# A change to a kernel

A Trainium2 kernel in Tile. Each change is traced through the code before it is run; then its result is given, and at the end why.

## The inputs

From the reference program:

~~~python
D_MODEL = 1024
BATCH = 1
SEQ = 512
DEPTH = 2
EPS = 1e-6
HG_HEADS = 4
HG_HEAD_DIM = 128
HG_DIM = HG_HEADS * HG_HEAD_DIM
GLA_HEADS = 4
GLA_DK = 64
GLA_DV = 128
GLA_KDIM = GLA_HEADS * GLA_DK
GLA_VDIM = GLA_HEADS * GLA_DV
GLA_RANK = 16
GLA_TAU = 16.0
LA_CHUNK = 64
NSA_HEADS = 8
NSA_KV_GROUPS = 2
NSA_REP = NSA_HEADS // NSA_KV_GROUPS
NSA_DH = 64
NSA_DIM = NSA_HEADS * NSA_DH
NSA_KV_DIM = NSA_KV_GROUPS * NSA_DH
CMP_STRIDE = 16
CMP_BLK = 2 * CMP_STRIDE
CMP_HID = 128
SLC_BLK = 64
N_SEL = 16
WIN = 512
Q_BLOCK = 128
ROPE_THETA = 500000.0
ROT_DIM = NSA_DH // 4
N_BRANCH = 3
FF_DIM = ((8 * D_MODEL // 3 + 255) // 256) * 256
IN_SPLITS = (HG_DIM, HG_DIM, HG_DIM, HG_DIM,
             GLA_KDIM, GLA_KDIM, GLA_VDIM, GLA_RANK, GLA_VDIM,
             NSA_DIM, NSA_KV_DIM, NSA_KV_DIM, NSA_KV_DIM, NSA_KV_DIM, NSA_KV_DIM, NSA_KV_DIM,
             3 * NSA_HEADS,
             N_BRANCH * D_MODEL)
IN_COLS = sum(IN_SPLITS)
_drawn_inputs = setup_inputs
def setup_inputs(seed: int = 0) -> dict:
    key = jax.random.key(seed)
    k = jax.random.split(key, 24)
    L, D = DEPTH, D_MODEL
    def nrm(kk, shape, scale):
        return jax.random.normal(kk, shape, jnp.float32) * scale
    def gain(kk, shape):
        return 1.0 + 0.02 * jax.random.normal(kk, shape, jnp.float32)
    return {
        'x': nrm(k[0], (BATCH, SEQ, D), 1.0),
        'norm1_g': gain(k[1], (L, D)),
        'w_in': nrm(k[2], (L, D, IN_COLS), D ** -0.5),
        'hg_lb': nrm(k[3], (L, HG_DIM), 0.5),
        'hg_norm_g': gain(k[4], (L, HG_DIM)),
        'gla_w2': nrm(k[5], (L, GLA_RANK, GLA_KDIM), GLA_RANK ** -0.5),
        'gla_b': nrm(k[6], (L, GLA_KDIM), 0.1),
        'gla_norm_g': gain(k[7], (L, GLA_VDIM)),
        'cmp_pos_k': nrm(k[8], (L, CMP_BLK, NSA_DH), 0.1),
        'cmp_pos_v': nrm(k[9], (L, CMP_BLK, NSA_DH), 0.1),
        'cmp_w1_k': nrm(k[10], (L, CMP_BLK * NSA_DH, CMP_HID), (CMP_BLK * NSA_DH) ** -0.5),
        'cmp_w2_k': nrm(k[11], (L, CMP_HID, NSA_DH), CMP_HID ** -0.5),
        'cmp_w1_v': nrm(k[12], (L, CMP_BLK * NSA_DH, CMP_HID), (CMP_BLK * NSA_DH) ** -0.5),
        'cmp_w2_v': nrm(k[13], (L, CMP_HID, NSA_DH), CMP_HID ** -0.5),
        'w_br_hg': nrm(k[14], (L, HG_DIM, D), HG_DIM ** -0.5),
        'w_br_gla': nrm(k[15], (L, GLA_VDIM, D), GLA_VDIM ** -0.5),
        'w_br_nsa': nrm(k[16], (L, NSA_DIM, D), NSA_DIM ** -0.5),
        'w_out': nrm(k[17], (L, D, D), D ** -0.5),
        'norm2_g': gain(k[18], (L, D)),
        'w_ffn_gate': nrm(k[19], (L, D, FF_DIM), D ** -0.5),
        'w_ffn_up': nrm(k[20], (L, D, FF_DIM), D ** -0.5),
        'w_ffn_down': nrm(k[21], (L, FF_DIM, D), FF_DIM ** -0.5),
        'final_norm_g': gain(k[22], (D,)),
    }
def setup_inputs(seed=0):
    import zlib
    import numpy as np
    out = dict(_drawn_inputs(seed))
    spreads = {}
    factors = {'hg_lb': 4.117,
     'hg_norm_g': 6.099,
     'gla_norm_g': 6.003,
     'cmp_pos_k': 45.945,
     'norm2_g': 2.836,
     'final_norm_g': 7.965,
     'cmp_pos_v': 5.005,
     'cmp_w1_k': 2.78,
     'cmp_w2_k': 2.839}
    for name, (base, spread) in spreads.items():
        noise = np.random.default_rng([zlib.crc32(name.encode()), seed]).standard_normal(out[name].shape)
        drawn = base * np.exp(spread * noise) if base else spread * noise
        out[name] = __import__('jax').numpy.asarray(drawn.astype(out[name].dtype))
    for name, factor in factors.items():
        out[name] = (out[name] * factor).astype(out[name].dtype)
    return out
~~~

## The kernel

This version passes the check below.

~~~python
from contextlib import ExitStack
import numpy as np
import concourse.bass as bass
import concourse.tile as tile
from concourse import mybir
F32 = mybir.dt.float32
F32R = mybir.dt.float32r
BF = mybir.dt.bfloat16
F16 = mybir.dt.float16
U8 = mybir.dt.uint8
AF = mybir.ActivationFunctionType
ALU = mybir.AluOpType
AX = mybir.AxisListType
MS = bass.MemoryType
P = 128
T = 512
NT = T // P
D = 1024
KD = D // P
DEPTH = 2
FF = 2816
NF = FF // P
EPS = 1e-6
LEVELS = (64, 32, 16, 8, 4, 2, 1)
NEG = -1e30
S14 = 2.0 ** 14
SPLITS = dict(hq=512, hf=512, hi=512, hog=512, gq=256, gk=256, gv=512, glr=16, gog=512,
              nq=512, nkc=128, nvc=128, nks=128, nvs=128, nkw=128, nvw=128, ngate=24, mgate=3072)
A_TILES = [("hq", 4), ("hf", 4), ("gk", 2), ("gq", 2), ("hog", 4), ("gog", 4), ("mgate", 24)]
N3 = 296
PIECES = {}
_at = 0
for _n, _c in A_TILES + [("hi", 4), ("gv", 4), ("n1", 4), ("n2", 4), ("wbr", 12), ("wout", 8),
                         ("gate", NF), ("up", NF), ("down", NF)]:
    PIECES[_n] = _at
    _at += _c
NPIECES = _at
SP = {}
_at = 0
for _n, _c in [("g1", 8), ("g2", 8), ("hgn", 4), ("glan", 4), ("glab", 2), ("posk", 16), ("posv", 16),
               ("l0", 4), ("l1", 4), ("w2k", 128), ("w2v", 64)]:
    SP[_n] = (_at, _c)
    _at += _c
NSP = _at
CF = {}
_at = 0
for _n, _c in [("ident", 128), ("causal", 128), ("cos", 32), ("sin", 32),
               ("cmpb", 128), ("cmp01", 128)]:
    CF[_n] = (_at, _c)
    _at += _c
NCF = _at
LAG1, LAG2 = 0, 0
PLAN = {"gla": (3, 1, 1, 1), "prep": (2,), "nsa": (2, 4, 6, 24)}
class Stream:
    def __init__(self, k, layer, first, per=8):
        self.k, self.layer, self.first, self.per = k, layer, first, per
        self.now, self.hl = -1, None
    def block(self, b):
        piece = b // self.per
        if piece != self.now:
            at = piece * self.per
            src = self.k.io["w"][self.layer, self.first + at // 8, :, at % 8 * P:at % 8 * P + self.per * P]
            self.now, self.hl = piece, self.k.weights(src, self.per * P)
        at = (b % self.per) * P
        return tuple(t[:, at:at + P] for t in self.hl)
class Kernel:
    def __init__(self, ctx, tc, io):
        self.tc, self.nc, self.io = tc, tc.nc, io
        self.cp = ctx.enter_context(tc.tile_pool(name="cp", bufs=1))
        self.sb = ctx.enter_context(tc.tile_pool(name="sb", bufs=1))
        self.pp = ctx.enter_context(tc.tile_pool(name="pp", bufs=1, space=MS.PSUM))
        self.dp = ctx.enter_context(tc.tile_pool(name="dp", bufs=1, space=MS.DRAM))
        self.uid = 0
        self.base = 0
        self.wcount = 0
        self.dense_last = None
        self.act_ins = []
        self.act_set = None
        self.act_name = None
        self.table("natural_log_exp_and_others")
    BUFS = dict(xt=1, xg=8, wraw=2, whi=2, wlo=2, y=16, nd=3, lq=8, ld=4, g=1, lr=2, w1=2, w2=2, w3=2,
                at=2, lv=2, v1=1, v2=1, v3=1, acc=1, rb=1, sc=1,
                mm=4, s=2, t=1, o=1)
    def name(self, tag):
        self.uid += 1
        return f"{tag}_{self.uid}"
    def st(self, tag, shape, dtype=F32):
        return self.sb.tile(shape, dtype, name=self.name(tag), tag=tag, bufs=self.BUFS.get(tag, 1))
    def pt(self, tag, shape, dtype=F32, label=""):
        return self.pp.tile(shape, dtype, name=self.name(tag + label), tag=tag, bufs=self.BUFS[tag])
    def hp(self, offset=6000):
        return self.tc.high_priority(offset=max(0, min(offset, self.tc.cur_priority - self.base)))
    def table(self, name):
        if name == self.act_name:
            return
        self.act_name = name
        ins = self.nc.scalar.preload_act_table_set(name)
        for i in self.act_ins:
            self.tc.add_manual_dep(ins.ins, i.name, mybir.DependencyInfo(
                mybir.DependencyClass.NoSync, mybir.DependencyReason.DATA), reason="table")
        self.act_ins = []
        self.act_set = ins.ins
    def act(self, out, in_, func, **kw):
        i = self.nc.scalar.activation(out, in_, func, **kw)
        if func not in (AF.Copy, AF.Identity, AF.Square):
            self.act_ins.append(i.ins)
            if self.act_set is not None:
                self.tc.add_manual_dep(i.ins, self.act_set.name, mybir.DependencyInfo(
                    mybir.DependencyClass.NoSync, mybir.DependencyReason.DATA), reason="table")
        return i
    def constants(self):
        nc, io = self.nc, self.io
        cf = self.cp.tile([P, NCF], F32, name="cf")
        nc.scalar.dma_start(cf, io["cf"])
        self.cf = {n: cf[:, a:a + c] for n, (a, c) in CF.items()}
        self.ident = self.cf["ident"]
        lm = self.cp.tile([P, 448], U8, name="lm")
        t = self.st("lq", [P, 448])
        nc.scalar.dma_start(t, io["lm"])
        nc.vector.tensor_copy(lm, t)
        self.lmask = lm.rearrange("p (l c) -> p l c", l=7)
        self.imask = self.cp.tile([P, P], U8, name="imask")
        nc.vector.tensor_copy(self.imask, self.ident)
        self.ident_b = self.cp.tile([P, P], BF, name="ident_b")
        nc.vector.tensor_copy(self.ident_b, self.ident)
        self.ident_h = self.cp.tile([P, P], F16, name="ident_h")
        nc.vector.tensor_copy(self.ident_h, self.ident)
        self.causal = self.cp.tile([P, P], BF, name="causal")
        nc.vector.tensor_copy(self.causal, self.cf["causal"])
        self.ones = self.cp.tile([P, P], F32, name="ones")
        nc.vector.memset(self.ones, 1.0)
        self.rmask = self.cp.tile([P, T], BF, name="rmask")
        nc.vector.memset(self.rmask, 1.0)
        nc.vector.memset(self.rmask.rearrange("p (c m) -> p c m", m=64)[:, :, 0:1], 0.0)
        self.eps = self.cp.tile([P, 1], F32, name="eps")
        nc.vector.memset(self.eps, EPS)
        self.one = self.ones[:, 0:1]
        self.tiny = self.cp.tile([P, 1], F32, name="tiny")
        nc.vector.memset(self.tiny, 1e-36)
        self.gf = self.cp.tile([P, 8], F32, name="gf")
        nc.scalar.dma_start(self.gf, io["gf"])
    def weights(self, src, n):
        nc = self.nc
        with self.hp():
            raw, hi, lo = (self.st(t, [P, n], d) for t, d in (("wraw", F32), ("whi", F32R), ("wlo", F32R)))
            nc.sync.dma_start(raw, src)
            nc.scalar.activation(hi, raw, AF.Copy)
            eng = nc.gpsimd if False else nc.vector
            self.wcount += 1
            eng.tensor_tensor(lo, raw, hi.bitcast(F32), op=ALU.subtract)
        return hi, lo
    def mm3(self, out, a, b, start, stop):
        mm = self.nc.tensor.matmul
        first = mm(out, a[0], b[0], start=start, stop=False)
        mm(out, a[0], b[1], start=False, stop=False)
        last = mm(out, a[1], b[0], start=False, stop=stop)
        if self.dense_last is not None:
            self.tc.add_manual_dep(first.ins, self.dense_last.name, mybir.DependencyInfo(
                mybir.DependencyClass.NoSync, mybir.DependencyReason.DATA), reason="dense order")
        self.dense_last = last.ins
    def split(self, hi, lo, x, scale=None):
        nc = self.nc
        nc.scalar.activation(hi, x, AF.Copy)
        nc.vector.tensor_tensor(lo, x, hi.bitcast(F32), op=ALU.subtract)
    def dense(self, stream, b0, rhs, label=""):
        return self.dense_many([(stream, b0)], rhs, label)[0]
    def dense_many(self, what, rhs, label=""):
        ps = [self.pt("mm", [P, T], label=label) for _ in what]
        n = len(rhs)
        for k in range(n):
            for p, (stream, b0) in zip(ps, what):
                self.mm3(p, stream.block(b0 + k), rhs[k], k == 0, k == n - 1)
        return ps
    def dense_t(self, pieces, xg, width, label=""):
        ps = [self.pt("mm", [P, T], label=label) for _ in range(NT)]
        k = 0
        for hi, lo in pieces:
            n = hi.shape[1] // width
            ki = [(c, i) for c in range(n) for i in range(NT)]
            if k + n == KD:
                ki = [(c, i) for i in range(NT) for c in range(n)]
            for c, i in ki:
                w = tuple(t[:, c * width:(c + 1) * width] for t in (hi, lo))
                x = tuple(t[:, i * P:(i + 1) * P] for t in xg[k + c])
                self.mm3(ps[i][:, :width], x, w, k + c == 0, k + c == KD - 1)
            k += n
        return ps
    def norm(self, x, g, tokens):
        nc = self.nc
        acc = self.st("og", [P, T])
        xg = []
        for k in range(KD):
            sq = acc if k == 0 else self.st("ld", [P, T])
            nc.scalar.activation(sq, x[:, k], AF.Square)
            if k:
                nc.vector.tensor_tensor(acc, acc, sq, op=ALU.add)
            t = self.st("xg", [P, 2, T], F32R)
            nc.scalar.activation(t[:, 0], x[:, k], AF.Copy, scale=g[:, k:k + 1])
            nc.vector.scalar_tensor_tensor(t[:, 1], x[:, k], g[:, k:k + 1], t[:, 0].bitcast(F32),
                                           op0=ALU.mult, op1=ALU.subtract)
            xg.append((t[:, 0], t[:, 1]))
        rb, rs = self.rstd(acc, tokens)
        return xg, rb, rs
    def rstd(self, acc, tokens):
        nc = self.nc
        with self.hp():
            ss = self.pt("t", [P, T])
            nc.tensor.matmul(ss, self.ones, acc, start=True, stop=True)
            rb = self.st("rb", [P, T])
            self.act(rb, ss, AF.Ln, scale=1.0 / D, bias=self.eps)
            self.act(rb, rb, AF.Exp, scale=-0.5)
            rs = None
            if tokens:
                ss = self.pt("t", [P, NT])
                for i in range(NT):
                    nc.tensor.matmul(ss[:, i:i + 1], acc[:, i * P:(i + 1) * P], self.one, start=True, stop=True)
                rs = self.st("rs", [P, NT])
                self.act(rs, ss, AF.Ln, scale=1.0 / D, bias=self.eps)
                self.act(rs, rs, AF.Exp, scale=-0.5)
        return rb, rs
    def logsig(self, out, x):
        nc = self.nc
        t = self.st("ld", [P, T])
        nc.vector.scalar_tensor_tensor(t, x, -1.0, x, op0=ALU.mult, op1=ALU.min)
        self.act(t, t, AF.Exp)
        self.act(t, t, AF.Ln, bias=self.one)
        nc.vector.scalar_tensor_tensor(out, x, 0.0, t, op0=ALU.min, op1=ALU.subtract)
    def hg_gates(self, l, h, K, B, x):
        nc = self.nc
        self.logsig(B, x)
        nc.vector.tensor_tensor(K, B, x, op=ALU.subtract)
        if l == 0:
            self.act(K, K, AF.Exp)
            return
        self.act(K, K, AF.Exp, bias=self.l1m[:, h:h + 1])
        nc.vector.tensor_scalar(B, B, self.ldiff[:, h:h + 1], None, op0=ALU.add)
        t = self.st("ld", [P, T])
        nc.vector.scalar_tensor_tensor(t, B, -1.0, B, op0=ALU.mult, op1=ALU.min)
        self.act(t, t, AF.Exp)
        self.act(t, t, AF.Ln, bias=self.one)
        nc.vector.scalar_tensor_tensor(B, B, 0.0, t, op0=ALU.max, op1=ALU.add)
        nc.vector.tensor_scalar(B, B, self.llb[:, h:h + 1], None, op0=ALU.add)
    def fit(self, xs, junk=None):
        nc = self.nc
        n = len(xs)
        acc = self.st("fa", [P, n])
        for i, x in enumerate(xs):
            nc.scalar.activation(self.st("w3", list(x.shape), BF) if junk is None else junk, x, AF.Square, accum_out=acc[:, i:i + 1])
        ps = self.pt("t", [P, n])
        nc.tensor.matmul(ps, self.ones, acc, start=True, stop=True)
        s = self.st("fs", [P, n])
        self.act(s, ps, AF.Ln, scale=S14 ** -2, bias=self.tiny)
        self.act(s, s, AF.Exp, scale=-0.5)
        inv = self.st("fi", [P, 1])
        if n == 2:
            nc.vector.tensor_tensor(inv, s[:, 0:1], s[:, 1:2], op=ALU.mult)
            nc.vector.reciprocal(inv, inv)
        else:
            nc.vector.reciprocal(inv, s)
        return s, inv
    def silu_to(self, out, x, s):
        nc = self.nc
        t = self.st("ld", [P, T])
        self.gate(t, x)
        nc.vector.scalar_tensor_tensor(out, x, s, t, op0=ALU.mult, op1=ALU.mult)
    def scan(self, B):
        self.nc.vector.tensor_tensor_scan(B, self.rmask, B, 0.0, op0=ALU.mult, op1=ALU.add)
    def attend(self, Q, K, B, heads, V, kc, done):
        nc, tc = self.nc, self.tc
        mm = nc.tensor.matmul
        ATs = []
        for _ in heads:
            at = self.st("at", [P, NT, T])
            nc.gpsimd.memset(at[:, :, 0:P], 0.0)
            ATs.append(at)
        prod = self.st("ld", [P, T])
        nc.vector.scalar_tensor_tensor(prod, Q, kc, K, op0=ALU.mult, op1=ALU.mult)
        for (p0, p1, _), at in zip(heads, ATs):
            ps = self.pt("s", [P, T])
            mm(ps, self.ones[p0:p1], prod[p0:p1], start=True, stop=True)
            nc.vector.copy_predicated(at[:, :, 0:P], self.imask[:, None].to_broadcast([P, NT, P]),
                                      ps.rearrange("p (j c) -> p j c", j=NT))
        pss = {}
        for li, L in enumerate(LEVELS):
            def halves(t):
                v = t.rearrange("p (g m) -> p g m", m=2 * L)
                return v[:, :, 0:L], v[:, :, L:]
            W = self.st("ld", [P, T])
            (wk, wq), (bk, bq) = halves(W), halves(B)
            ref = bk[:, :, L - 1:L].to_broadcast([P, T // (2 * L), L])
            nc.vector.tensor_tensor(wk, ref, bk, op=ALU.subtract)
            if L == 64:
                self.act(wk, wk, AF.Exp)
                self.act(wq, bq, AF.Exp)
            else:
                nc.vector.tensor_tensor(wq, bq, ref, op=ALU.subtract)
                self.act(W, W, AF.Exp)
            nc.vector.scalar_tensor_tensor(wk, wk, kc, halves(K)[0], op0=ALU.mult, op1=ALU.mult)
            nc.vector.tensor_tensor(wq, wq, halves(Q)[1], op=ALU.mult)
            w1, w2 = (self.st(f"w{n}", [P, T], F16) for n in (1, 2))
            nc.scalar.activation(w1, W, AF.Copy)
            nc.vector.tensor_tensor(w2, W, w1, op=ALU.subtract)
            for n, ((p0, p1, _), at) in enumerate(zip(heads, ATs)):
                if li % 2 == 0:
                    pss[n] = self.pt("s", [P, 2, NT, 64])
                ps = pss[n][:, li % 2]
                for j in range(NT):
                    a, b = [], []
                    for w in (w1, w2):
                        c = w[p0:p1, j * P:(j + 1) * P]
                        a.append(c)
                        b.append(c.rearrange("p (g m) -> p g m", m=2 * L)[:, :, L:])
                    for m, (x, y) in enumerate(((0, 1), (1, 0), (0, 0))):
                        mm(ps[:, j], a[x], b[y], start=m == 0, stop=m == 2)
                nc.vector.copy_predicated(
                    at[:, :, 0:P].rearrange("p j (g m) -> p j g m", m=2 * L)[:, :, :, L:],
                    self.lmask[:, li].rearrange("p (g m) -> p g m", m=L)[:, None].to_broadcast([P, NT, 64 // L, L]),
                    ps.rearrange("p j (g m) -> p j g m", m=L))
        v = B.rearrange("p (j c m) -> p j c m", c=2, m=64)
        s2 = self.st("s2", [P, NT])
        nc.vector.tensor_tensor(s2, v[:, :, 0, 63], v[:, :, 1, 63], op=ALU.add)
        e2 = self.st("e2", [P, NT])
        self.act(e2, s2, AF.Exp)
        Qt = self.st("ld", [P, T])
        q = Qt.rearrange("p (j c m) -> p j c m", c=2, m=64)
        nc.vector.tensor_tensor(q[:, 1:, 1], v[:, 1:, 1], v[:, 1:, 0, 63:64].to_broadcast([P, 3, 64]), op=ALU.add)
        nc.vector.tensor_copy(q[:, 1:, 0], v[:, 1:, 0])
        self.act(Qt[:, P:], Qt[:, P:], AF.Exp)
        nc.vector.tensor_tensor(Qt[:, 0:P], Qt[:, 3 * P:], Q[:, 3 * P:], op=ALU.mult)
        nc.vector.tensor_tensor(Qt[:, P:3 * P], Qt[:, P:3 * P], Q[:, P:3 * P], op=ALU.mult)
        nc.vector.tensor_scalar(Qt[:, 3 * P:], Qt[:, 0:P], e2[:, 2:3], None, op0=ALU.mult)
        Kt = self.st("lr", [P, T])
        k = Kt.rearrange("p (j c m) -> p j c m", c=2, m=64)
        nc.vector.tensor_tensor(k[:, 0:3, 1], v[:, 0:3, 1, 63:64].to_broadcast([P, 3, 64]), v[:, 0:3, 1], op=ALU.subtract)
        nc.vector.tensor_tensor(k[:, 0:3, 0], s2[:, 0:3, None].to_broadcast([P, 3, 64]), v[:, 0:3, 0], op=ALU.subtract)
        self.act(Kt[:, 0:3 * P], Kt[:, 0:3 * P], AF.Exp)
        nc.vector.tensor_tensor(Kt[:, 0:3 * P], Kt[:, 0:3 * P], K[:, 0:3 * P], op=ALU.mult)
        nc.vector.tensor_scalar(Kt[:, 3 * P:], Kt[:, 0:P], e2[:, 1:2], None, op0=ALU.mult)
        outs = []
        for (p0, p1, vc), at in zip(heads, ATs):
            def kt(n):
                return Kt[p0:p1, n * P:(n + 1) * P]
            ps = self.pt("s", [P, T])
            mm(ps[:, 0:P], kt(0), Qt[p0:p1, P:2 * P], start=True, stop=True)
            mm(ps[:, P:2 * P], kt(2), Qt[p0:p1, 0:P], start=True, stop=True)
            mm(ps[:, 2 * P:], kt(1), Qt[p0:p1, 2 * P:], start=True, stop=True)
            nc.scalar.activation(at[:, 0:3:2, P:2 * P], ps[:, 0:2 * P].rearrange("p (j c) -> p j c", j=2), AF.Copy, scale=kc)
            nc.scalar.activation(at[:, 1, P:3 * P], ps[:, 2 * P:], AF.Copy, scale=kc)
            ps = self.pt("s", [P, 2 * P])
            mm(ps, kt(3), Qt[p0:p1, 2 * P:], start=True, stop=True)
            nc.scalar.activation(at[:, 0, 2 * P:], ps, AF.Copy, scale=kc)
            o = self.pt("o", [P, T])
            for j in range(NT):
                mm(o[:, j * P:], V[:, j, vc * P:(vc + 1) * P], at[:, j, 0:T - j * P], start=j == 0, stop=j == NT - 1)
            outs.append(done(o, vc))
        return outs
    def finish(self, o, g, inv, kc, x, tag):
        nc = self.nc
        gi = self.st("gi", [P, 1])
        nc.vector.tensor_scalar(gi, inv, g, 1.0 / kc, op0=ALU.mult, op1=ALU.mult)
        sq = self.st("ld", [P, T])
        nc.scalar.activation(sq, o, AF.Square, scale=inv)
        ss = self.pt("t", [P, T])
        nc.tensor.matmul(ss, self.ones, sq, start=True, stop=True)
        t = self.st("ld", [P, T])
        nc.vector.tensor_scalar(t, x, -44.0, None, op0=ALU.max)
        self.act(t, t, AF.Exp, scale=-1.0)
        self.act(t, t, AF.Ln, bias=self.one)
        r = self.st("lr", [P, T])
        self.act(r, ss, AF.Ln, scale=kc ** -2 / P, bias=self.eps)
        nc.vector.scalar_tensor_tensor(t, r, 0.5, t, op0=ALU.mult, op1=ALU.add)
        self.act(t, t, AF.Exp, scale=-1.0)
        nc.vector.scalar_tensor_tensor(x, o, gi, x, op0=ALU.mult, op1=ALU.mult)
        nc.vector.tensor_tensor(x, x, t, op=ALU.mult)
        hi, lo = self.st(tag, [P, T], F32R), self.st(tag, [P, T], F32R)
        self.split(hi, lo, x)
        return hi, lo
    def evac(self, tag, ps, rb, scale=None):
        t = self.st(tag, [P, T])
        with self.hp():
            if scale is None:
                self.nc.vector.tensor_tensor(t, ps, rb, op=ALU.mult)
            else:
                self.nc.vector.scalar_tensor_tensor(t, ps, scale, rb, op0=ALU.mult, op1=ALU.mult)
        return t
    def evac_v(self, ps, rs):
        V = self.st("lv", [P, NT, T])
        with self.hp():
            for i in range(NT):
                self.nc.scalar.activation(V[:, i], ps[i], AF.Copy, scale=rs[:, i:i + 1])
        return V
    def rope(self, nd, i, n):
        nc = self.nc
        v = nd.rearrange("p h u d -> p (h u) d")[:, 0:2 * n]
        a, b = v[:, :, 0:8], v[:, :, 8:16]
        sh = [P, 2 * n, 8]
        c, s = (self.cf[k].rearrange("p (i d) -> p i d", i=NT)[:, i:i + 1].to_broadcast(sh) for k in ("cos", "sin"))
        tm = self.st("ld", [P, 4, 128])
        t = [tm[:, m, 0:16 * n].rearrange("p (h d) -> p h d", d=8) for m in range(4)]
        nc.vector.tensor_tensor(t[0], a, c, op=ALU.mult)
        nc.vector.tensor_tensor(t[1], b, s, op=ALU.mult)
        nc.vector.tensor_tensor(t[2], b, c, op=ALU.mult)
        nc.vector.tensor_tensor(t[3], a, s, op=ALU.mult)
        nc.vector.tensor_tensor(a, t[0], t[1], op=ALU.subtract)
        nc.vector.tensor_tensor(b, t[2], t[3], op=ALU.add)
    def spread(self, ps, rs, i):
        nd = self.st("nd", [P, 8, 2, 64])
        with self.hp():
            self.nc.scalar.activation(nd, ps.rearrange("p (h u d) -> p h u d", u=1, d=64).to_broadcast([P, 8, 2, 64]),
                                      AF.Copy, scale=rs[:, i:i + 1])
        return nd
    def layer(self, l, x, sp):
        nc, tc, io = self.nc, self.tc, self.io
        mm = nc.tensor.matmul
        sp = {n: sp[:, a:a + c] for n, (a, c) in SP.items()}
        self.table("natural_log_exp_and_others")
        if l:
            d = self.st("lbt", [P, 8])
            nc.vector.tensor_tensor(d[:, 0:4], sp["l1"], sp["l0"], op=ALU.subtract)
            nc.vector.tensor_tensor(d[:, 4:8], sp["l0"], sp["l1"], op=ALU.subtract)
            t = self.st("lbt2", [P, 8])
            nc.vector.scalar_tensor_tensor(t, d, -1.0, d, op0=ALU.mult, op1=ALU.min)
            self.act(t, t, AF.Exp)
            self.act(t, t, AF.Ln, bias=self.one)
            nc.vector.scalar_tensor_tensor(d, d, 0.0, t, op0=ALU.min, op1=ALU.subtract)
            self.llb, self.l1m = d[:, 0:4], d[:, 4:8]
            self.ldiff = self.st("ldiff", [P, 4])
            nc.vector.tensor_tensor(self.ldiff, self.l1m, self.llb, op=ALU.subtract)
        if l:
            xd = self.dp.tile([P, KD, T], F32, name=f"xd{l}")
            nc.gpsimd.dma_start(xd, x)
        else:
            xd = io["xT"]
        xg, rb, rs = self.norm(x, sp["g1"], True)
        def A(name, n, tag, scale=None):
            return self.evac(tag, self.dense(Stream(self, l, PIECES[name] + n), 0, xg, f"{name}{n}"), rb, scale)
        def Bg(name):
            s = [self.weights(io["w"][l, PIECES[name] + n], D) for n in range(4)]
            return self.dense_t(s, xg, T, name)
        yh, yg, m = [], [], []
        QS = Vg = small = None
        wbr = Stream(self, l, PIECES["wbr"], 4)
        def pair(h):
            if h == 0:
                p = self.dense_many([(Stream(self, l, PIECES[n]), 0) for n in ("hq", "hf")], xg, "hqf0")
                return [self.evac("lq", t, rb) for t in p]
            return [A(n, h, "lq") for n in ("hq", "hf")]
        def gpair(r):
            return A("gq", r, "lq", scale=0.125), A("gk", r, "lq")
        QKg = []
        QK = [pair(0)]
        Vh = self.evac_v(Bg("hi"), rs)
        QK.append(pair(1))
        for h in range(4):
            Q, K = QK[h]
            s, inv = self.fit([Q])
            self.silu_to(Q, Q, s)
            B = self.st("lq", [P, T])
            self.hg_gates(l, h, K, B, K)
            self.scan(B)
            def done(o, n):
                nonlocal QS, Vg, small
                if h == 0:
                    QS = self.nsa_q(Bg, rs)
                if h == 1:
                    Vg = self.evac_v(Bg("gv"), rs)
                    QK.append(pair(2))
                if h == 2:
                    small = self.small(l, xg, rs)
                    QK.append(pair(3))
                if h == 3:
                    QKg.append(gpair(0))
                return self.finish(o, sp["hgn"][:, n:n + 1], inv, S14, A("hog", n, "og"), "y")
            yh += self.attend(Q, K, B, [(0, P, h)], Vh, S14, done)
        v12, sg, glrT = small
        steps = [(br, d) for br in range(3) for d in range(KD)]
        g2 = []
        def fill(n):
            for _ in range(n):
                if not steps:
                    return
                br, d = steps.pop(0)
                if br == 2:
                    g2.append(self.mgate(A, br, d, "y"))
                else:
                    self.branch(A, br, (yh, yg)[br], m, d, wbr)
        for r in range(2):
            Q, K = QKg[r]
            s, inv = self.fit([Q, K])
            nc.vector.tensor_scalar(Q, Q, s[:, 0:1], None, op0=ALU.mult)
            nc.vector.tensor_scalar(K, K, s[:, 1:2], None, op0=ALU.mult)
            gw2 = self.st("w3", [16, 256])
            nc.sync.dma_start(gw2, io["gw2"][l])
            ps = self.pt("t", [P, T])
            mm(ps, gw2[:, r * P:(r + 1) * P], glrT, start=True, stop=True)
            z = self.st("ld", [P, T])
            nc.vector.tensor_scalar(z, ps, sp["glab"][:, r:r + 1], None, op0=ALU.add)
            B = self.st("lq", [P, T])
            self.logsig(B, z)
            nc.vector.tensor_scalar(B, B, 0.0625, None, op0=ALU.mult)
            self.scan(B)
            def done(o, n):
                fill(PLAN["gla"][n])
                if n == 0:
                    QKg.append(gpair(1))
                return self.finish(o, sp["glan"][:, n:n + 1], inv, 1.0, A("gog", n, "og"), "lq")
            yg += self.attend(Q, K, B, [(0, 64, 2 * r), (64, P, 2 * r + 1)], Vg, 1.0, done)
        yn = self.nsa(l, sp, Bg, rs, QS, *v12, sg, fill)
        for d in range(KD):
            self.branch(A, 2, yn, m, d, wbr, g2[d])
        m = self.split_m(m)
        x = self.st("xt", [P, KD, T])
        nc.gpsimd.dma_start(x, xd)
        s = Stream(self, l, PIECES["wout"])
        for n in range(KD):
            ps = self.dense(s, n * KD, m)
            with self.hp():
                nc.vector.tensor_tensor(x[:, n], x[:, n], ps, op=ALU.add)
        self.table("natural_log_exp_and_others")
        xg, rb, _ = self.norm(x, sp["g2"], False)
        self.table("silu_and_others")
        acts = self.act_slots()
        for f in range(NF):
            what = [(Stream(self, l, PIECES[n] + f), 0) for n in ("gate", "up")]
            pair = self.dense_many(what, xg, "f") if f == 0 else [self.dense(*w, xg, "f") for w in what]
            t1, t2 = (self.evac("ld", p, rb) for p in pair)
            self.act(t1, t1, AF.Silu)
            nc.vector.tensor_tensor(t1, t1, t2, op=ALU.mult)
            self.split(*acts[f], t1)
        s = Stream(self, l, PIECES["down"])
        for n in range(KD):
            ps = self.dense(s, n * NF, acts)
            with self.hp():
                nc.vector.tensor_tensor(x[:, n], x[:, n], ps, op=ALU.add)
        return x
    def act_slots(self):
        r = []
        for tag, n in (("y", 8), ("lq", 4)):
            for _ in range(n):
                r.append((self.st(tag, [P, T], F32R), self.st(tag, [P, T], F32R)))
        for tag in ("lv", "at"):
            for _ in range(2):
                t = self.st(tag, [P, 4, T], F32R)
                r += [(t[:, 0], t[:, 1]), (t[:, 2], t[:, 3])]
        for _ in range(2):
            t = self.st("nd", [P, 2, T], F32R)
            r.append((t[:, 0], t[:, 1]))
        return r
    def gate(self, x, src=None):
        nc = self.nc
        nc.vector.tensor_scalar(x, x if src is None else src, -44.0, None, op0=ALU.max)
        self.act(x, x, AF.Exp, scale=-1.0)
        self.act(x, x, AF.Ln, bias=self.one)
        self.act(x, x, AF.Exp, scale=-1.0)
    def branch(self, A, br, y, m, d, s, g=None):
        nc = self.nc
        ps = self.dense(s, (br * KD + d) * 4, y, f"br{br}d{d}")
        if g is None:
            g = self.mgate(A, br, d, "g" if br else "y")
        with self.hp():
            nc.vector.tensor_tensor(g, g, ps, op=ALU.mult)
        if br == 0:
            m.append(g)
        else:
            nc.vector.tensor_tensor(m[d], m[d], g, op=ALU.add)
    def mgate(self, A, br, d, tag):
        g = A("mgate", br * KD + d, tag)
        self.gate(g)
        return g
    def split_m(self, m):
        slots = []
        for _ in range(2):
            t = self.st("lv", [P, 4, T], F32R)
            slots += [(t[:, 0], t[:, 1]), (t[:, 2], t[:, 3])]
        for _ in range(4):
            slots.append((self.st("lq", [P, T], F32R), self.st("lq", [P, T], F32R)))
        for d in range(KD):
            self.split(*slots[d], m[d])
        return slots
    def small(self, l, xg, rs):
        nc, io = self.nc, self.io
        ps3 = self.dense_t([self.weights(io["w3"][l, :, a:b], b - a) for a, b in ((0, 888), (888, 1776), (1776, 2368))],
                           xg, N3, "n3")
        v1, v2 = (self.st(f"v{n}", [P, NT, 256], F16) for n in (1, 2))
        sg = self.st("sg", [P, NT, 24])
        glr = self.st("glr", [P, NT, 16])
        vf = self.st("nd", [P, NT, 256])
        with self.hp():
            for i in range(NT):
                sc = rs[:, i:i + 1]
                nc.scalar.activation(vf[:, i], ps3[i][:, 0:256], AF.Copy, scale=sc)
                nc.scalar.activation(sg[:, i], ps3[i][:, 256:280], AF.Copy, scale=sc)
                nc.scalar.activation(glr[:, i], ps3[i][:, 280:296], AF.Copy, scale=sc)
        s, inv = self.fit([vf], v2.bitcast(BF))
        nc.scalar.activation(v1, vf, AF.Copy, scale=s)
        nc.vector.scalar_tensor_tensor(v2, vf, s, v1, op0=ALU.mult, op1=ALU.subtract)
        nc.vector.tensor_scalar(sg, sg, -80.0, None, op0=ALU.max)
        self.act(sg, sg, AF.Exp, scale=-1.0)
        nc.vector.tensor_scalar(sg, sg, 1.0, None, op0=ALU.add)
        nc.vector.reciprocal(sg, sg)
        g12 = sg.rearrange("p i (h b) -> p i h b", b=3)[:, :, :, 1:3]
        nc.vector.tensor_scalar(g12, g12, inv, None, op0=ALU.mult)
        ps = self.pt("t", [16, T])
        for i in range(NT):
            nc.tensor.transpose(ps[:, i * P:(i + 1) * P], glr[:, i], self.ident)
        glrT = self.st("glrT", [16, T])
        nc.scalar.activation(glrT, ps, AF.Copy)
        return (v1, v2), sg, glrT
    def nsa_q(self, Bg, rs):
        nc, tp = self.nc, self.nc.tensor.transpose
        QS = self.st("xt", [P, 8, T], F32R)
        ps = Bg("n1")
        for i in range(NT):
            nd = self.spread(ps[i], rs, i)
            self.rope(nd, i, 8)
            c = slice(i * P, (i + 1) * P)
            for hh in range(2):
                pt = self.pt("t", [P, 4, P])
                for h in range(4):
                    tp(pt[:, h], nd[:, hh * 4 + h].rearrange("p u d -> p (u d)"), self.ident)
                q = QS[:, hh * 4:hh * 4 + 4, c]
                nc.scalar.activation(q, pt, AF.Copy, scale=0.125)
                nc.vector.scalar_tensor_tensor(q[64:], pt[64:], 0.125, q[64:].bitcast(F32),
                                               op0=ALU.mult, op1=ALU.subtract)
        return QS
    def nsa(self, l, sp, Bg, rs, QS, v1, v2, sg, fill):
        nc, io = self.nc, self.io
        mm, tp = nc.tensor.matmul, nc.tensor.transpose
        KH, KL = (self.st("lv", [P, 2, NT, 2, P], F32R) for _ in range(2))
        KAB = [self.st("nd", [P, 2 * 512 + 8]) for _ in range(2)]
        for t in KAB:
            nc.gpsimd.memset(t[:, 1024:], 0.0)
        ps = Bg("n2")
        for i in range(NT):
            nd = self.spread(ps[i], rs, i)
            self.rope(nd, i, 6)
            pt = self.pt("t", [P, 4, P])
            for n in range(4):
                tp(pt[:, n], nd[:, 2 + n].rearrange("p u d -> p (u d)"), self.ident)
            kv = pt.rearrange("p (b g) c -> p b g c", b=2)
            kh, kl = (t[:, :, i].rearrange("p g b c -> p b g c") for t in (KH, KL))
            nc.scalar.activation(kh, kv, AF.Copy)
            nc.vector.tensor_tensor(kl, kv, kh.bitcast(F32), op=ALU.subtract)
            pt = self.pt("t", [P, 4, P])
            for n, h in enumerate((0, 1, 6, 7)):
                tp(pt[:, n], nd[:, h].rearrange("p u d -> p (u d)"), self.ident)
            for n, pos in enumerate(("posk", "posv")):
                for par in range(2):
                    rows = slice(par * 64, par * 64 + 64)
                    src = pt[rows, 2 * n:2 * n + 2].rearrange("p g (m c u) -> p g m c u", c=8, u=2)[:, :, :, :, par]
                    for ab in range(2):
                        dst = KAB[n][rows, ab * 512:(ab + 1) * 512].rearrange("p (g m c) -> p g m c", g=2, c=8)
                        nc.vector.tensor_tensor(
                            dst[:, :, i * 8:(i + 1) * 8], src,
                            sp[pos][rows, ab * 8:(ab + 1) * 8][:, None, None].to_broadcast([64, 2, 8, 8]), op=ALU.add)
        fill(PLAN["prep"][0])
        hidT = []
        for n in range(2):
            pt = self.pt("t", [64, P])
            for pc in range(16):
                if pc % 4 == 0:
                    w1 = self.st("lr", [P, T])
                    nc.sync.dma_start(w1, io["cw1"][l, n, :, pc * P:pc * P + T])
                ab, q = pc // 8, pc % 8
                a = ab * 520 + q
                mm(pt, KAB[n][:, a:a + 505:8], w1[:, pc % 4 * P:(pc % 4 + 1) * P], start=pc == 0, stop=pc == 15)
            xx = self.st("hx", [64, P])
            nc.vector.tensor_copy(xx, pt)
            z = self.st("hz", [64, P])
            nc.vector.tensor_tensor(z, xx, xx, op=ALU.mult)
            nc.vector.tensor_scalar(z, z, 0.044715, 1.0, op0=ALU.mult, op1=ALU.add)
            nc.vector.tensor_tensor(z, z, xx, op=ALU.mult)
            nc.vector.tensor_scalar(z, z, -50.0, None, op0=ALU.max)
            self.act(z, z, AF.Exp, scale=-2.0 * float(np.sqrt(2.0 / np.pi)))
            nc.vector.tensor_scalar(z, z, 1.0, None, op0=ALU.add)
            nc.vector.reciprocal(z, z)
            nc.vector.tensor_tensor(z, z, xx, op=ALU.mult)
            pt = self.pt("t", [P, 2, 32])
            tp(pt.rearrange("p g n -> p (g n)"), z, self.ident[0:64, 0:64])
            h = self.st(f"hidT{n}", [P, 2, 3 * n + 1, 32])
            nc.gpsimd.memset(h, 0.0)
            nc.vector.tensor_copy(h[:, :, :, 0:31], pt[:, :, None, 0:31].to_broadcast([P, 2, 3 * n + 1, 31]))
            hidT.append(h)
        SC = self.st("nd", [P, NT, 8, 32])
        vbd = []
        for g in range(2):
            pt = self.pt("t", [P, 32])
            mm(pt, sp["w2k"], hidT[0][:, g, 0], start=True, stop=True)
            kp = []
            for n in range(2):
                t = self.st("lr", [P, 640], F32R)
                nc.gpsimd.memset(t[:, 0:512].bitcast(F32), 0.0)
                kp.append(t)
            dg = [t.rearrange("p (r c) -> p r c", c=160)[:, :, 0:32] for t in kp]
            src = pt[:, None].to_broadcast([P, 4, 32])
            nc.scalar.activation(dg[0], src, AF.Copy)
            nc.vector.tensor_tensor(dg[1], src, dg[0].bitcast(F32), op=ALU.subtract)
            ps = self.pt("s", [P, T])
            for r in range(4):
                for n in range(2):
                    mm(ps, kp[n][:, r * P:(r + 1) * P], QS[:, g * 4 + r], start=r + n == 0, stop=r + n == 4)
            sct = self.st("ld", [P, T])
            nc.scalar.activation(sct, ps, AF.Copy)
            pt = self.pt("t", [P, NT, 4, 32])
            for i in range(NT):
                tp(pt[:, i].rearrange("p r n -> p (r n)"), sct[:, i * P:(i + 1) * P], self.ident)
            nc.vector.tensor_tensor(
                SC[:, :, g * 4:(g + 1) * 4], pt,
                self.cf["cmpb"].rearrange("p (i u n) -> p i u n", i=NT, u=1).to_broadcast([P, NT, 4, 32]), op=ALU.add)
            pt = self.pt("t", [P, 64])
            mm(pt, hidT[1][:, g].rearrange("p r n -> p (r n)"), sp["w2v"], start=True, stop=True)
            vb = self.st("w3", [P, 4, 64])
            nc.gpsimd.memset(vb, 0.0)
            for r in range(4):
                nc.scalar.activation(vb[32 * r:32 * r + 32, r], pt[32 * r:32 * r + 32], AF.Copy)
            vbd.append(vb)
        mc = self.st("mc", [P, NT * 8])
        s3 = SC.rearrange("p i h n -> p (i h) n")
        nc.vector.tensor_reduce(mc, s3, axis=AX.X, op=ALU.max)
        nc.vector.tensor_tensor(s3, s3, mc[:, :, None].to_broadcast([P, 32, 32]), op=ALU.subtract)
        self.act(s3, s3, AF.Exp)
        nc.vector.tensor_tensor(SC, SC, self.cf["cmp01"].rearrange("p (i u n) -> p i u n", i=NT, u=1).to_broadcast([P, NT, 8, 32]),
                                op=ALU.mult)
        fc = self.st("fc", [P, NT, 8])
        f2 = fc.rearrange("p i h -> p (i h)")
        nc.vector.tensor_reduce(f2, s3, axis=AX.X, op=ALU.add)
        nc.vector.tensor_scalar(f2, f2, 0.5, None, op0=ALU.max)
        nc.vector.reciprocal(f2, f2)
        gates = sg.rearrange("p i (h b) -> p i h b", b=3)
        nc.vector.tensor_tensor(fc, fc, gates[:, :, :, 0], op=ALU.mult)
        yh, yl = (self.st("at", [P, 4, T], F32R) for _ in range(2))
        Ys = {}
        def start(i):
            ac = self.st("ld", [P, 2, P])
            pt = self.pt("t", [P, 2, P])
            for g in range(2):
                tp(pt[:, g], SC[:, i, g * 4:(g + 1) * 4].rearrange("p r n -> p (r n)"), self.ident)
            nc.scalar.activation(ac, pt, AF.Copy)
            po = self.pt("o", [P, 8, 64])
            for g in range(2):
                mm(po[:, g * 4:(g + 1) * 4].rearrange("p h d -> p (h d)"), ac[:, g],
                   vbd[g].rearrange("p r d -> p (r d)"), start=True, stop=True)
            Y = Ys[i] = self.st("og", [P, 8, 64])
            nc.vector.tensor_tensor(Y, po, fc[:, i, :, None].to_broadcast([P, 8, 64]), op=ALU.mult)
        def scores(u):
            i, h, brs = u["i"], u["h"], u["brs"]
            if u["new"]:
                start(i)
            g, n, nb = h // 4, len(brs), (i + 1) * P
            q = QS[:, h, i * P:(i + 1) * P]
            ps = self.pt("s", [P, i + 1, n, P])
            b0 = brs[0]
            for t, kk in enumerate((KH, KL)):
                mm(ps, q, kk[:, g, 0:i + 1, b0:b0 + n], start=t == 0, stop=False)
            for b in range(n):
                mm(ps[:, i, b], self.ident_b, self.causal, start=False, stop=b == n - 1)
            pv = ps.rearrange("p j b c -> p b j c")
            nm, sums = self.st("nm", [P, n]), self.st("sums", [P, n])
            nc.vector.tensor_reduce(nm, pv, axis=AX.XY, op=ALU.max, negate=True)
            a = self.st("ld", [P, n, nb])
            for b in range(n):
                self.act(a[:, b].rearrange("p (j c) -> p j c", c=P), pv[:, b], AF.Exp,
                         bias=nm[:, b:b + 1], accum_out=sums[:, b:b + 1])
            af = a.rearrange("p b c -> p (b c)")
            ah, al = (self.st(t, [P, n * nb], F16) for t in ("w1", "w2"))
            nc.vector.tensor_copy(ah, af)
            nc.vector.tensor_tensor(al, af, ah, op=ALU.subtract)
            u.update(ah=ah, al=al, sums=sums, w=n * nb, nb=nb)
        def turn(u):
            w = u["w"]
            pt = self.pt("t", [P, 2, w], F16)
            for t, src in enumerate((u["ah"], u["al"])):
                for j in range(w // P):
                    tp(pt[:, t, j * P:(j + 1) * P], src[:, j * P:(j + 1) * P], self.ident_h)
            aT = u["aT"] = self.st("lr", [P, 2, w], F16)
            nc.scalar.activation(aT, pt, AF.Copy)
        def values(u):
            i, h, brs, aT, nb, sums = (u[k] for k in ("i", "h", "brs", "aT", "nb", "sums"))
            g, b0, n = h // 4, brs[0], len(brs)
            po = self.pt("o", [P, n, 64])
            for b in range(n):
                br = b0 + b
                seq = [(j, t, v) for j in range(i + 1) for t, v in ((0, v1), (0, v2), (1, v1))]
                for m, (j, t, v) in enumerate(seq):
                    mm(po[:, b], aT[:, t, b * nb + j * P:b * nb + (j + 1) * P],
                       v[:, j, br * 128 + g * 64:br * 128 + g * 64 + 64], start=m == 0, stop=m == len(seq) - 1)
            f = self.st("f", [P, n])
            nc.vector.reciprocal(f, sums)
            nc.vector.tensor_tensor(f, f, gates[:, i, h, 1 + b0:1 + b0 + n], op=ALU.mult)
            Y = Ys[i]
            for b in range(n):
                nc.vector.scalar_tensor_tensor(Y[:, h], po[:, b], f[:, b:b + 1], Y[:, h], op0=ALU.mult, op1=ALU.add)
            if u["last"]:
                stop(i)
        def stop(i):
            fill(PLAN["nsa"][i])
            pt = self.pt("t", [P, 4, P])
            for c in range(4):
                tp(pt[:, c], Ys[i][:, 2 * c:2 * c + 2].rearrange("p h d -> p (h d)"), self.ident)
            c = slice(i * P, (i + 1) * P)
            nc.scalar.activation(yh[:, :, c], pt, AF.Copy)
            nc.vector.tensor_tensor(yl[:, :, c], pt, yh[:, :, c].bitcast(F32), op=ALU.subtract)
        units = []
        for i in range(NT):
            us = [dict(i=i, h=h, brs=brs, new=False, last=False)
                  for h in range(8) for brs in (((0, 1),) if i < 2 else ((0,), (1,)))]
            us[0]["new"] = us[-1]["last"] = True
            units += us
        n = len(units)
        for u in range(n + LAG2):
            if u < n:
                scores(units[u])
            if 0 <= u - LAG1 < n:
                turn(units[u - LAG1])
            if 0 <= u - LAG2 < n:
                values(units[u - LAG2])
        return [(yh[:, c], yl[:, c]) for c in range(4)]
    def final(self, x):
        nc = self.nc
        self.table("natural_log_exp_and_others")
        acc = self.st("og", [P, T])
        for k in range(KD):
            sq = acc if k == 0 else self.st("ld", [P, T])
            nc.scalar.activation(sq, x[:, k], AF.Square)
            if k:
                nc.vector.tensor_tensor(acc, acc, sq, op=ALU.add)
        rb, _ = self.rstd(acc, False)
        for k in range(KD):
            o = self.st("lq", [P, T])
            nc.vector.scalar_tensor_tensor(o, x[:, k], self.gf[:, k:k + 1], rb, op0=ALU.mult, op1=ALU.mult)
            nc.sync.dma_start(self.io["out"][:, k], o)
def build(tc, io):
    with ExitStack() as ctx:
        k = Kernel(ctx, tc, io)
        nc = tc.nc
        x = k.st("xt", [P, KD, T])
        for l in range(DEPTH):
            sp = k.st("sp", [P, NSP])
            nc.scalar.dma_start(sp, io["sp"][l])
            if l == 0:
                for n in range(KD):
                    nc.sync.dma_start(x[:, n], io["xT"][:, n])
                    if n == 0:
                        k.base = tc.cur_priority
                k.constants()
            x = k.layer(l, x, sp)
        k.final(x)
def constants():
    cf = np.zeros((P, NCF), np.float32)
    lm = np.zeros((P, 7 * 64), np.float32)
    def put(n, v):
        a, c = CF[n]
        cf[:, a:a + c] = np.asarray(v, np.float32).reshape(P, c)
    r = np.arange(P)
    put("ident", np.eye(P))
    put("causal", np.where(r[None, :] > r[:, None], NEG, 0.0))
    inv = np.float32(500000.0) ** (-np.arange(0, 16, 2, dtype=np.float32) / np.float32(16))
    ang = (np.arange(T, dtype=np.float32)[:, None] * inv[None, :].astype(np.float32)).astype(np.float32)
    put("cos", np.cos(ang).reshape(NT, P, 8).transpose(1, 0, 2))
    put("sin", np.sin(ang).reshape(NT, P, 8).transpose(1, 0, 2))
    t = np.arange(T).reshape(NT, P).T[:, :, None]
    n = np.arange(32)[None, None]
    ok = (16 * n + 31 <= t) & (n < 31)
    put("cmpb", np.where(ok, 0.0, NEG))
    put("cmp01", ok)
    for li, L in enumerate(LEVELS):
        q = np.array([g * 2 * L + L + m for g in range(64 // L) for m in range(L)])
        lm[:, li * 64:(li + 1) * 64] = (r[:, None] // (2 * L) == q[None] // (2 * L)) & (r[:, None] % (2 * L) < L)
    return cf, lm
def pack(inp):
    f = {n: np.ascontiguousarray(np.asarray(v)) for n, v in inp.items()}
    off, at = {}, 0
    for n, c in SPLITS.items():
        off[n] = (at, at + c)
        at += c
    def col(l, n):
        return f["w_in"][l][:, off[n][0]:off[n][1]]
    def tiles(w):
        k, n = w.shape
        return w.reshape(k // P, P, n // P, P).transpose(2, 0, 1, 3)
    def pieces(blocks):
        b = blocks.reshape(-1, 8, P, P)
        return b.transpose(0, 2, 1, 3).reshape(-1, P, D)
    def cols(w):
        return w.reshape(4, 2, P, T).transpose(0, 2, 1, 3).reshape(4, P, D)
    ws, w3s, sps = [], [], []
    for l in range(DEPTH):
        kv = {n: col(l, n) for n in ("nkc", "nks", "nkw", "nvc", "nvs", "nvw")}
        parts = [pieces(tiles(col(l, n))) for n, _ in A_TILES]
        parts += [cols(col(l, "hi")), cols(col(l, "gv")), cols(col(l, "nq")),
                  cols(np.concatenate([kv["nkc"], kv["nks"], kv["nkw"], kv["nvc"]], 1))]
        br = np.stack([tiles(f[n][l]) for n in ("w_br_hg", "w_br_gla", "w_br_nsa")])
        parts.append(pieces(br))
        parts += [pieces(tiles(f[n][l])) for n in ("w_out", "w_ffn_gate", "w_ffn_up", "w_ffn_down")]
        ws.append(np.concatenate(parts, 0))
        c3 = np.concatenate([kv["nvs"], kv["nvw"], col(l, "ngate"), col(l, "glr")], 1)
        w3s.append(c3.reshape(KD, P, N3).transpose(1, 0, 2).reshape(P, KD * N3))
        def vec(v):
            return v.reshape(-1, P).T
        def pos(v):
            return v.reshape(16, P).T
        w2k = f["cmp_w2_k"][l]
        sps.append(np.concatenate([vec(f["norm1_g"][l]), vec(f["norm2_g"][l]), vec(f["hg_norm_g"][l]),
                                   vec(f["gla_norm_g"][l]), vec(f["gla_b"][l]), pos(f["cmp_pos_k"][l]),
                                   pos(f["cmp_pos_v"][l]), vec(f["hg_lb"][0]), vec(f["hg_lb"][1]),
                                   w2k, w2k, f["cmp_w2_v"][l]], 1))
    cf, lm = constants()
    c = np.ascontiguousarray
    cw1 = np.stack([f["cmp_w1_k"], f["cmp_w1_v"]], 1).reshape(DEPTH, 2, 16, P, P).transpose(0, 1, 3, 2, 4)
    return {
        "xT": c(f["x"][0].T.reshape(KD, P, T).transpose(1, 0, 2)),
        "w": c(np.stack(ws)), "w3": c(np.stack(w3s)), "sp": c(np.stack(sps)), "gw2": f["gla_w2"],
        "cw1": c(cw1.reshape(DEPTH, 2, P, 16 * P)), "gf": c(f["final_norm_g"].reshape(KD, P).T),
        "cf": cf, "lm": lm,
    }
def kernel(**inputs):
    import concourse.bacc as _bacc
    from concourse.bass_utils import run_bass_kernel_spmd as _run
    arrays = pack(inputs)
    nc = _bacc.Bacc("TRN2", target_bir_lowering=False, num_devices=1)
    io = {n: nc.dram_tensor(n, a.shape, mybir.dt.from_np(a.dtype), kind="ExternalInput").ap()
          for n, a in arrays.items()}
    io["out"] = nc.dram_tensor("out", (P, KD, T), F32, kind="ExternalOutput").ap()
    with tile.TileContext(nc) as tc:
        build(tc, io)
    r = _run(nc, [arrays], core_ids=[0])
    o = np.asarray(r.results[0]["out"])
    return np.ascontiguousarray(o.transpose(2, 1, 0).reshape(1, T, D))
~~~

## The check

Each version is built for the chip and then run in the instruction-level simulator with its race detector on. The run must end, and the outputs must be finite and agree with the reference within bounds. A version can fail by a data race, a semaphore race, a deadlock, NaN or inf, wrong values, a read of memory that it has not written, or a refusal by the build. The simulator fills memory that was never written with NaN and refuses most reads of bytes that still belong to an earlier tile. Tile gives a tile its slot at its first write; tiles of one tag take their slots in the order in which the code first writes them, while other ready work may be reordered; a deadlock over slots is found when the kernel is built.

## Change 1, to the kernel above

~~~diff
--- before.py
+++ after.py
@@ -49,7 +49,7 @@
     CF[_n] = (_at, _c)
     _at += _c
 NCF = _at
-LAG1, LAG2 = 0, 0
+LAG1, LAG2 = 0, 1
 PLAN = {"gla": (3, 1, 1, 1), "prep": (2,), "nsa": (2, 4, 6, 24)}
 class Stream:
     def __init__(self, k, layer, first, per=8):
@@ -78,7 +78,7 @@
         self.act_set = None
         self.act_name = None
         self.table("natural_log_exp_and_others")
-    BUFS = dict(xt=1, xg=8, wraw=2, whi=2, wlo=2, y=16, nd=3, lq=8, ld=4, g=1, lr=2, w1=2, w2=2, w3=2,
+    BUFS = dict(xt=1, xg=8, wraw=2, whi=2, wlo=2, y=16, nd=3, lq=8, ld=4, g=1, nm=2, sums=4, f=2, lr=2, w1=2, w2=2, w3=2,
                 at=2, lv=2, v1=1, v2=1, v3=1, acc=1, rb=1, sc=1,
                 mm=4, s=2, t=1, o=1)
     def name(self, tag):
~~~

### Trace

1. The hunks.
 - `LAG1, LAG2 = 0, 0` becomes `0, 1`: the unit loop in `nsa` runs one extra trip and calls `values` one unit late. It touches tags `lr` (aT), `sums`, `f`, `o`, `og` and the dictionary `Ys`.
 - `BUFS` gains `nm=2, sums=4, f=2`. These tags previously took the default of 1 in `self.BUFS.get(tag, 1)`. `og`, `o` and `t` are untouched.

2. Space. Bytes per partition:
 - xt 16384, xg 32768, wraw/whi/wlo 24576, y 32768: 106496.
 - nd 3 x 4128 = 12384, lq 16384, ld 8192, g 2048, lr 2 x 2560 = 5120: 150624.
 - w1/w2 4096, w3 2048, at 16384, lv 16384, v1/v2 4096, rb and og 4096: 197728.
 - constants about 5280, sp 1032, glrT 2048, hx/hz 1024, hidT 1280, sg/glr/fc/mc 896: about 209290.
 - Thirteen tiny tags at about 32 bytes each: about 209700.
 - The growth is one `nm`, three `sums` and one `f` slot, about 160 bytes, giving about 209860. The limit of about 208 KiB is about 212,800. It fits.

3. Loop by hand. `units` has 16 + 16 + 16 + 16 = 64 entries: 8 heads with one unit each for i = 0 and 1, then 8 heads with two units for i = 2 and 3. That makes 8 + 8 + 16 + 16 = 48, correcting the first figure.
 - Trip 0: scores(0), turn(0); `0 <= -1` is false, so no values.
 - Trip 1: scores(1), turn(1), values(0).
 - Trip 30: scores(30), turn(30), values(29).
 - Trip 48: only values(47). The index guards hold at both ends, and every unit is served once.

4. Do the delayed reads outlive their slots? `values(u-1)` reads aT and `sums` of u-1. aT(u) takes the second `lr` slot; aT(u+1) needs the slot of aT(u-1), whose last reader is in values(u-1), written earlier in the code. `sums` has four slots and at most two are live. `nm` is read only inside scores, and `f` only inside values. `ah` and `al` end at turn(u). All of these close on the slot counts.

5. PSUM within an ordinary trip. `s` has two slots, released by the Exp reads. `t` is released by `nc.scalar.activation(aT, pt, AF.Copy)`. In values(u-1), `o` is written and then read by the `scalar_tensor_tensor` into Y. No `o` tile is held across trips, so a middle trip closes.

6. The boundary between row blocks. Unit 7 is the last of i = 0 and unit 8 has `new` set. Trip 8 issues scores(8), which calls start(1), then turn(8), then values(7), which calls stop(0). Previously values(7) and stop(0) came before start(1).

7. What does start(1) take? `po = self.pt("o", [P, 8, 64])`, with `o=1`, then `Y = Ys[i] = self.st("og", [P, 8, 64])`, with `og` absent from `BUFS`, so one slot. Its first write is `nc.vector.tensor_tensor(Y, po, fc[...]...)`. Is Ys[0] finished by then? No: values(7) still runs `nc.vector.scalar_tensor_tensor(Y[:, h], po[:, b], ..., Y[:, h], ...)` on Ys[0], and stop(0) transposes `Ys[i][:, 2 * c:2 * c + 2]`. A tile's release depends on all its accessors, so Ys[1] gets the `og` slot only after both.

8. Could the scheduler reorder values(7) ahead and escape? values(7) needs `po = self.pt("o", [P, n, 64])`. First writes within a tag keep code order, so start(1)'s `po` takes the only `o` slot first. It is freed after its reader, the write of Ys[1]. This gives a ring:
 - the Ys[1] write waits for the `og` slot of Ys[0];
 - Ys[0] waits for the accumulation in values(7) and the transposes in stop(0);
 - values(7)'s matmuls wait for the `o` slot of start(1);
 - that slot waits for the Ys[1] write.
 No member can go first. Independently, first-write order on `o` is fixed, so priority cannot open the ring.

9. Remaining places. `ac` in start(1) uses `ld` and its `t` tile is copied out at once, adding no second ring. `Ys` is keyed by i, so values(7) names the right tile; the data would be correct if both slots existed. `fill` in stop(0) uses `mm`, `g` and `y`, but is only reached after the blocked instructions. The final values(47) meets no start and closes.

10. Weighing. Space, indices and the `sums`/`nm`/`f` slots hold. The ring over `og` and `o` at the first block boundary is present on every schedule and appears while slots are assigned, before any value is computed. The forecast is a deadlock found by the build.

Verdict before the run: it deadlocks (chance of passing: 3 in 100).

### Result

The version deadlocked.

~~~text
DeadlockException: Deadlock detected!
Tile sp_1729_9518 (needed by I-9519, InstDMACopy from kernel.py::839) is waiting for a slot of tag 'sp' of pool 'sb' (bufs=1); all of that tag's slots are held by sp_2_68.
Tile xt_1354_6961 (needed by I-6962, InstDMACopy from kernel.py::513) is waiting for a slot of tag 'xt' of pool 'sb' (bufs=1); all of that tag's slots are held by xt_104_652.
Tile o_794_4389 (needed by I-4390, InstMatmult from kernel.py::785) is waiting for a slot of tag 'o' of pool 'pp' (bufs=1); all of that tag's slots are held by o_784_4358.
Tile og_785_4361 (needed by I-4362, InstTensorTensor from kernel.py::744) is waiting for a slot of tag 'og' of pool 'sb' (bufs=1); all of that tag's slots are held by og_703_4091.
Tile f_834_4607 (needed by I-4608, InstReciprocal from kernel.py::788) is waiting for a slot of tag 'f' of pool 'sb' (bufs=2); all of that tag's slots are held by f_795_4396, f_824_4563.
Tile t_821_4539 (needed by I-4540, InstMatmult from kernel.py::774) is waiting for a slot of tag 't' of pool 'pp' (bufs=1); all of that tag's slots are held by t_814_4517.
Tile w1_839_4623 (needed by I-4625, InstTensorCopy from kernel.py::766) is waiting for a slot of tag 'w1' of pool 'sb' (bufs=2); all of that tag's slots are held by w1_819_4535, w1_829_4579.
Tile sums_857_4706 (needed by I-4709, InstActivation from kernel.py::104) is waiting for a slot of tag 'sums' of pool 'sb' (bufs=4); all of that tag's slots are held by sums_817_4530, sums_827_4574, sums_837_4618, sums_847_4662.
Tile s_875_4788 (needed by I-4789, InstMatmult from kernel.py::754) is waiting for a slot of tag 's' of pool 'pp' (bufs=2); all of that tag's slots are held by s_855_4700, s_865_4744.
Tile whi_1322_6811 (needed by I-6814, InstActivation from kernel.py::147) is waiting for a slot of tag 'whi' of pool 'sb' (bufs=2); all of that tag's slots are held by whi_1314_6769, whi_1318_6790.
[cut]
~~~

## Trying a fix

Steps 7 and 8 found this fault: `og_785_4361` is Ys[1], kept out by `og_703_4091` (Ys[0]), while `o_794_4389` in values(7) waits for start(1)'s `o_784_4358`. Calling `start(i)` from `values` makes it lag too, without another `og` slot.

~~~diff
--- before.py
+++ after.py
@@ -745,6 +745,4 @@
         def scores(u):
             i, h, brs = u["i"], u["h"], u["brs"]
-            if u["new"]:
-                start(i)
             g, n, nb = h // 4, len(brs), (i + 1) * P
             q = QS[:, h, i * P:(i + 1) * P]
@@ -777,4 +775,6 @@
         def values(u):
             i, h, brs, aT, nb, sums = (u[k] for k in ("i", "h", "brs", "aT", "nb", "sums"))
+            if u["new"]:
+                start(i)
             g, b0, n = h // 4, brs[0], len(brs)
             po = self.pt("o", [P, n, 64])
~~~

Trip 8 then runs values(7) and stop(0); start(1) follows in trip 9, inside values(8). Every `og` and `o` slot is released by code written before its next taker. Y is still initialised before its first accumulation. `aT` needs two `lr` slots and `sums` two of four. No tile is added, so about 209860 of about 212,800 bytes stands. The remaining risk is an unseen ring through `ld`, `t` or the scheduler, which looks small. Chance of passing: 93 in 100.

The patched version passed the check.

The passing run confirms that no slot ring remains and that the outputs agree; the patched version was not run on a chip. The patch cures the fault and keeps the one-unit lag of `values`. It gives up the early issue of `start(i)` ahead of the previous block's last `values`. By the code, `og=2` in `BUFS` would also break the ring, for 2048 bytes more, about 211908 of about 212,800.

## Why change 1 failed

The deciding rules are first writes of one tag in code order and the release of a slot after all accessors of its tile. The first is stated with the check; the second is how Tile frees slots. With one slot per tag, a tile's last use must not depend on a tile that queues behind its successor. In the kernel before the change, `LAG2 = 0` put the last `values` of a block and its `stop` ahead of the next `start`.

On a chip. The build stops while the instructions are being ordered, so no program exists and nothing reaches a chip.

The trace in hindsight. Steps 6 to 8 decided it.

Step 4 says of `sums` "at most two are live". That holds only in code order: the message shows all four held, sums_817, sums_827, sums_837 and sums_847, since `scores` of later units ran ahead.

Step 9 says `fill` "is only reached after the blocked instructions". Its dense and gate work needs neither `o` nor `og`, and ready work may be reordered; the message has the build already waiting at whi_1322.

The space sum, recounted, stands at about 209860 bytes. The patched version adds no tile and builds, so the doubt over space is settled. The trace named no second fault, and the run showed none.

To carry over. When a software lag moves the consumer of an accumulator tile behind the start of the next one, check at the block boundary whether the accumulator's tag has a slot for both. If it has one, the new start waits for the old tile's last use, and a ring closes if that last use in turn needs a slot that the waiting start holds, as with the `o` slot here. Then give a tag of the ring another slot, or let the start lag with the consumer.
